# A change to a kernel

A Trainium2 kernel in raw Bass. Each change is traced through the code before it is run; then its result is given, and at the end why.

## The inputs

From the reference program:

~~~python
D_MODEL = 1024
BATCH = 1
SEQ = 1024
DEPTH = 1
DEC_BATCH = 8
DEC_SEQ = 1
PAST_LEN = 8192
PAGE_SIZE = 128
CONV_DIM = D_MODEL // 2
CONV_WIDTH = 31
RET_HEADS = 4
RET_QK_DIM = 128
RET_V_DIM = 256
RET_QK_WIDTH = RET_HEADS * RET_QK_DIM
RET_V_WIDTH = RET_HEADS * RET_V_DIM
RET_CHUNK = 128
FFN_DIM = 4 * D_MODEL
ROPE_BASE = 10000.0
EPS = 1e-6
IN_SIZES = (CONV_DIM, CONV_DIM, RET_QK_WIDTH, RET_QK_WIDTH, RET_V_WIDTH, RET_V_WIDTH, D_MODEL, D_MODEL)
IN_COLS = sum(IN_SIZES)
IN_SPLITS = [int(s) for s in np.cumsum(IN_SIZES)[:-1]]
kernel_name = "gated_conformer_retention_decoder_step"
_drawn_inputs = setup_inputs
def setup_inputs(seed: int = 0) -> dict:
    key = jax.random.key(seed)
    ks = jax.random.split(key, 20)
    f32 = jnp.float32
    def nrm(k, shape, scale):
        return jax.random.normal(k, shape, f32) * scale
    def gain(k, n):
        return 1.0 + nrm(k, (DEPTH, n), 0.02)
    return {
        "x_prompt": nrm(ks[0], (BATCH, SEQ, D_MODEL), 1.0),
        "x_sample": nrm(ks[1], (DEC_BATCH, DEC_SEQ, D_MODEL), 1.0),
        "cache_conv": nrm(ks[2], (DEPTH, DEC_BATCH, CONV_WIDTH - 1, CONV_DIM), 0.5),
        "state_ret": nrm(ks[3], (DEPTH, DEC_BATCH, RET_HEADS, RET_QK_DIM, RET_V_DIM), 0.5),
        "norm_mix_pre": gain(ks[4], D_MODEL),
        "norm_mix_post": gain(ks[5], D_MODEL),
        "w_in": nrm(ks[6], (DEPTH, D_MODEL, IN_COLS), D_MODEL ** -0.5),
        "w_dw": nrm(ks[7], (DEPTH, CONV_WIDTH, CONV_DIM), CONV_WIDTH ** -0.5),
        "b_dw": nrm(ks[8], (DEPTH, CONV_DIM), 0.01),
        "conv_ln_w": gain(ks[9], CONV_DIM),
        "conv_ln_b": nrm(ks[10], (DEPTH, CONV_DIM), 0.01),
        "w_conv_out": nrm(ks[11], (DEPTH, CONV_DIM, D_MODEL), CONV_DIM ** -0.5),
        "w_ret_out": nrm(ks[12], (DEPTH, RET_V_WIDTH, D_MODEL), RET_V_WIDTH ** -0.5),
        "w_o": nrm(ks[13], (DEPTH, D_MODEL, D_MODEL), D_MODEL ** -0.5),
        "norm_ffn_pre": gain(ks[14], D_MODEL),
        "norm_ffn_post": gain(ks[15], D_MODEL),
        "w_ffn_up": nrm(ks[16], (DEPTH, D_MODEL, FFN_DIM), D_MODEL ** -0.5),
        "w_ffn_down": nrm(ks[17], (DEPTH, FFN_DIM, D_MODEL), FFN_DIM ** -0.5),
    }
def setup_inputs(seed=0):
    import zlib
    import numpy as np
    out = dict(_drawn_inputs(seed))
    spreads = {}
    factors = {'norm_mix_post': 3.626,
     'b_dw': 5.328,
     'conv_ln_w': 12.313,
     'conv_ln_b': 23.229,
     'norm_ffn_pre': 12.868,
     'norm_ffn_post': 17.837}
    for name, (base, spread) in spreads.items():
        noise = np.random.default_rng([zlib.crc32(name.encode()), seed]).standard_normal(out[name].shape)
        drawn = base * np.exp(spread * noise) if base else spread * noise
        out[name] = __import__('jax').numpy.asarray(drawn.astype(out[name].dtype))
    for name, factor in factors.items():
        out[name] = (out[name] * factor).astype(out[name].dtype)
    return out
~~~

## The kernel

This version passes the check below. Parts that the changes do not touch are left out, as marked.

~~~python
from contextlib import ExitStack
import numpy as np
import concourse.bass as bass
from concourse import mybir
F32 = mybir.dt.float32
F32R = mybir.dt.float32r
ALU = mybir.AluOpType
ACT = mybir.ActivationFunctionType
P = 128
D_MODEL = 1024
SEQ = 1024
DEC = 8
T = SEQ + DEC
CHUNKS = 3
CH = T // CHUNKS
KT = D_MODEL // P
# ... lines 17 to 39 left out
UNITS = FFN // P // 2
GROUPS = UNITS // QK
UPV = UNITS - DIRECT
NV = UPV + UNITS
# ... lines 44 to 48 left out
G_XSTAT = 0
# ... lines 50 to 62 left out
def build(nc, xT, wseq, vecs, wdwT, cacheT, s_in, rope, mask_d, ident_d,
# ... lines 64 to 68 left out
    with ExitStack() as ctx:
# ... lines 70 to 118 left out
        xsq, _ = place("xsq", [P, CHUNKS, KT * CH], F32, a_E)
# ... lines 120 to 131 left out
        ones, _ = place("ones", [P, P])
# ... lines 133 to 158 left out
        ps = ctx.enter_context(nc.psum_tensor("ps", [P, 8, 512], F32))
        B6, B7 = ps[:, 6, :], ps[:, 7, :]
        def pset(g, n=CH):
            return ps[:, 3 * (g % 2):3 * (g % 2) + 3, 0:n]
        def pch(g, c):
            return ps[:, 3 * (g % 2) + c, 0:CH]
# ... lines 165 to 179 left out
        ps_free = [sem("ps_free0"), sem("ps_free1")]
# ... lines 181 to 184 left out
        x_one = sem("x_one")
        x_st = sem("x_st")
        x_ln = sem("x_ln")
        x_rs = sem("x_rs")
        x_sc = sem("x_sc")
# ... lines 190 to 297 left out
        E_FFN = E_WOB + 2 * CHUNKS + 2
# ... lines 299 to 302 left out
        while len(BANKS) < NV:
            a_, b_, c_ = BANKS[-1]
            BANKS.append((c_, a_, b_))
        def step_done(v, i):
            return 2 * (STEPS * v + i) + 2
# ... lines 308 to 310 left out
        def evicted(e, v, name):
            if v < UPV and name in EV_UP_A:
                e.wait_ge(ev_a, 4 * v + EV_UP_A[name])
            elif v < UPV:
# ... lines 315 to 351 left out
            x, kh, th = X_OF[i]
            hi, lo = (t[:, KHALVES[kh], HALVES[th]][:, ks, :] for t in ((fx_h, fx_l), (tx_h, tx_l))[x])
            return e.tensor_tensor(lo, src[:, ks, :], hi.bitcast(F32), ALU.subtract)
        def taken(e, g, shift=0):
            e.wait_ge(ps_free[g % 2], shift + (g // 2 + 1))
        def free_set(pe, g, shift=0):
# ... lines 358 to 363 stand in the diff
        block = ctx.enter_context(nc.Block())
        @block.sync
        def _(sp):
            for i in (0, 2):
                sp.dma_start(x_in[:, 2 * i:2 * i + 2, 0:CH], xT[:, 2 * i:2 * i + 2, 0:CH]).then_inc(x0_ld[i], 16)
            for i in range(2):
# ... lines 370 to 386 left out
            def store_quads(u):
                g, j = divmod(u, QK)
                sp.wait_ge(u_lo, u + 1)
                sp.dma_start(qscr[g, :, :, j, :].rearrange("s p n -> p s n"), quad_h[:].bitcast(F32)).then_inc(st_q[u % 2], 16)
                sp.dma_start(uscr[g, 3:7, :, j, :].rearrange("s p n -> p s n"), hq_rows(u, 4, 8)
                             ).then_inc(st_q[u % 2], 16)
            def load_operand(g, k):
                if g == 1 and k < 2:
                    lo_made(sp, 0, k + 2)
                elif g > 1:
                    lo_made(sp, g - 1, k)
                sp.dma_start(staged_h(g, k), uscr[g, OP_SLOT[SPLIT[k]]]).then_inc(stg_ld[k], 16)
            def load_quads(g, i):
# ... lines 400 to 402 left out
                sp.wait_ge(pm, step_done(UPV + QK * g - 1, i))
# ... lines 404 to 407 left out
            store_quads(0)
            for v in range(NV):
                d = v - UPV
                p, g = d % 4, d // 4
                if v + 1 < NV:
# ... lines 413 to 423 left out
                if v in H_STORE:
                    sp.wait_ge(h_dve, CHUNKS)
                    sp.wait_ge(h_pool, CHUNKS)
                    k = 2 * H_STORE.index(v)
# ... lines 428 to 437 left out
                        stored(sp, u)
                        quads_stored(sp, u)
                    load_operand(0, 2)
                    load_operand(0, 3)
                if v >= UPV - 1 and p == 3 and v + 1 < NV:
                    for i in range(2, 5):
# ... lines 444 to 451 stand in the diff
                if d == 2:
                    store_quads(UNITS - 1)
                if d >= 0 and p == 1 and g + 1 < GROUPS:
                    if g + 2 == GROUPS:
                        stored(sp, UNITS - 2)
                        stored(sp, UNITS - 1)
# ... lines 458 to 464 left out
                if v == NV - 3:
# ... lines 466 to 468 left out
            sp.wait_ge(pm, step_done(NV - 1, 0))
# ... lines 470 to 489 left out
        def _(pool):
            pool.memset(zero[:], 0.0).then_inc(z_init, 1)
            pool.wait_ge(z_init, 1)
            def split(s, n, loads, used, hi=None, lo=None):
# ... lines 494 to 498 left out
                pool.tensor_tensor(hi, raw[:, s, :], zero[:, 0:1].broadcast_to([P, SLOT]), ALU.add
# ... lines 500 to 519 left out
            def add_x(c):
                cs = slice(c * CH, (c + 1) * CH)
                pool.wait_ge(m_sc, 2 * c + 2)
                pool.tensor_tensor(h_res[:, 4:8, cs], mix[:, 4:8, cs], h_res[:, 4:8, cs], ALU.add
# ... lines 524 to 530 left out
            for c in range(CHUNKS):
# ... lines 532 to 543 left out
            for v in range(NV):
                for i in range(STEPS):
                    low(v, i)
            for t in range(2):
# ... lines 548 to 551 left out
                pool.tensor_tensor(f, f, hms[:, ts].unsqueeze(1).broadcast_to([P, KT - YD, HT]), ALU.mult
# ... lines 553 to 556 left out
                pool.tensor_tensor(f, f, x, ALU.add).then_inc(y_pool, 1)
        @block.tensor
        def _(pe):
# ... lines 560 to 564 left out
            def tile_mms(place_, sub, xs, k, g, first, last, chunks=range(CHUNKS), w=W):
                for n, (a, b) in enumerate(PARTS):
                    for c in chunks:
                        out = pe.matmul(pch(g, c), w[a][:, place_, sub * P:(sub + 1) * P],
                                        xs[b][:, k, c * CH:(c + 1) * CH],
                                        start=(first and n == 0), stop=(last and n == 2))
                return out
            def group8(g, slot, xs, gshift=0, sshift=0, between=None, before=None):
                free_set(pe, g, gshift)
                for half in range(2):
                    pe.wait_ge(w_split, sshift + (slot + half + 1))
                    for sub in range(SLOT_TILES):
# ... lines 577 to 579 left out
                        out = tile_mms((slot + half) % HL, sub, xs, k, g, k == 0, k == KT - 1)
# ... lines 581 to 584 left out
            def stat_group(g, src, n, sem_):
                free_set(pe, g)
                for c in range(CHUNKS):
                    for j in range(n):
                        out = pe.matmul(pch(g, c), ones[:], src(j, c), start=(j == 0), stop=(j == n - 1))
                out.then_inc(sem_, 1)
            pe.wait_ge(c_init, 1)
            def x_stat(c, k, first, last):
                if c < 2:
# ... lines 594 to 600 stand in the diff
                for k in range(a, b):
                    if c == 0 and k % SLOT_TILES == 0:
                        pe.wait_ge(w_split, t + 2 * (k // SLOT_TILES) + 1)
                    if t == 0:
                        pe.wait_ge(xn_hi, c * KT + k + 1)
                        pe.wait_ge(xn_lo, c * KT + k + 1)
                    out = tile_mms(k // SLOT_TILES, k % SLOT_TILES, XN, k, G_U + t, k == 0, k == KT - 1,
# ... lines 608 to 614 left out
            for k in range(4, KT):
                out = pe.matmul(pch(G_XSTAT, 1), ones[:], xsq[:, 1, k * CH:(k + 1) * CH], start=False, stop=(k == KT - 1))
# ... lines 617 to 645 left out
            def chunk_a(p, n, col):
# ... lines 647 to 649 left out
                for h in range(2):
                    pe.matmul(B6[:, h * RC:(h + 1) * RC], kt_b[:, h, :], qk[p][:, h, bass.ds(col, RC)],
                              start=True, stop=True)
                for h in range(2):
                    pe.transpose(B6[:, (2 + h) * RC:(3 + h) * RC], kt_b[:, h, :], ident[:])
# ... lines 655 to 657 left out
            def chunk_b(p, n, col):
                pe.wait_ge(vt_rdy, n + 1)
                pe.wait_ge(pk_rdy, n * 3 + 3)
                for h in range(2):
                    for e in range(2):
                        o = B6[:, (2 * h + e) * RC:(2 * h + e + 1) * RC]
# ... lines 664 to 680 left out
            def ret_slot(p, g, slot, xs, k0, ktiles, u, c, gshift, sshift):
# ... lines 682 to 685 left out
                for half in range(2):
                    for sub in (2 * half, 2 * half + 1):
                        k = k0 + sub
                        out = tile_mms(slot % HL, sub, xs, k, g, k == 0, k == ktiles - 1)
                    if half == 0:
                        chunk_a(p, n, c * RC)
                    else:
                        last = out
                return last, n
# ... lines 695 to 713 left out
            pe.wait_ge(rope_done, 2 * CHUNKS)
# ... lines 715 to 721 left out
            def out_stats(p, turn):
                def between(k):
# ... lines 724 to 729 left out
                    elif i == 1:
# ... lines 731 to 733 left out
                    pe.matmul(ps[:, 6 + i % 2, 0:CH], ones[:], osq[:, i % 2, 0:CH],
                              start=True, stop=True).then_inc(on_st, 1)
                return between
            qkv(1, out_stats(0, {i + 2: i for i in range(2 * CHUNKS)}))
            pe.wait_ge(rope_done, 4 * CHUNKS)
            taken(pe, G_QKV[1] + 6)
            pe.wait_ge(v_smp, 1)
            v_decode(1)
            with pe.Fori(0, 2) as i:
                for t in range(2):
# ... lines 744 to 751 left out
                    for j in range(2):
                        last = decode_out(g, j, j, n - 1 + j)
                    last.then_inc(mm, 1)
# ... lines 755 to 783 left out
            def mix_stat(c):
# ... lines 785 to 789 left out
                pe.matmul(ps[:, 6 + c % 2, 0:CH], ones[:], gbuf[:, 3, c * CH:(c + 1) * CH],
                          start=True, stop=True).then_inc(m_st, 1)
            for c in range(CHUNKS):
                for half in range(2):
                    g = G_WOB + 2 * c + half
                    free_set(pe, g)
                    for m in range(2):
                        for k in range(KT):
# ... lines 798 to 800 left out
                            for n, (a, b) in enumerate(PARTS):
                                sub = k % SLOT_TILES
                                out = pe.matmul(pch(g, m), (wo_h, wo_l)[a][:, slot, sub * P:(sub + 1) * P],
# ... lines 804 to 809 left out
            def up_mms(c, g, k, slot, first, last):
                for n, (a, b) in enumerate(PARTS):
                    out = pe.matmul(pch(g, c), DIRECT_W[slot][a][:, (k % SLOT_TILES) * P:(k % SLOT_TILES + 1) * P],
                                    FX[b][:, k, c * CH:(c + 1) * CH],
                                    start=(first and n == 0), stop=(last and n == 2))
# ... lines 815 to 830 left out
            for j in range(2):
                g = G_FFN + 2 + j
                free_set(pe, g)
                for half in range(2):
                    pe.wait_ge(w_split, S_FFN + 4 + 2 * j + half + 1)
                    for k in range(QK * half, QK * half + QK):
                        for c in range(CHUNKS):
# ... lines 838 to 840 left out
            def bank_ready(v, i, s):
                if i == 0 and v == 0:
                    taken(pe, G_FFN + 2)
                elif i == 0:
                    evicted(pe, v - 1, "e5")
                elif i == 1 and v == 0:
                    taken(pe, G_FFN + 3)
                elif i == 1:
                    evicted(pe, v - 1, "e7")
                elif i == 2 and v:
                    evicted(pe, v - 1, "e2")
                elif i == 3:
                    evicted(pe, v, "e1")
                elif i == 4:
                    evicted(pe, v, "e3")
                elif i == 5:
                    evicted(pe, v, "e4")
                elif i == 6:
                    evicted(pe, v, "e6b" if s else "e6a")
            def product(v, i, between=None):
# ... lines 861 to 867 left out
                if v >= UPV and (v - UPV) % 4 == 0:
                    if i in SPLIT:
                        lo_made(pe, (v - UPV) // 4, SPLIT.index(i))
# ... lines 871 to 885 left out
            def h_stat(t):
# ... lines 887 to 890 left out
                for s in range(2):
                    out = pe.matmul(ps[:, 6 + s, 0:HC], ones[:], hms[:, t * HT + s * HC:t * HT + (s + 1) * HC],
                                    start=True, stop=True)
                out.then_inc(h_st, 1)
            def f_ones(row, first, last, n):
                for s in range(2):
                    out = pe.matmul(ps[:, 2 * n + s, 0:HC], ones[:], hq_g[:, row, s * HC:(s + 1) * HC],
                                    start=first, stop=last)
# ... lines 899 to 905 left out
            for v in range(NV):
                for i in range(STEPS):
                    product(v, i, first_half_ones if (v, i) == (NV - 1, STEPS - 2) else None)
# ... lines 909 to 911 left out
            evicted(pe, NV - 1, "e2")
            f_ones(4, True, False, BANKS[NV - 1][1])
            f_ones(6, False, False, BANKS[NV - 1][1])
            pe.wait_ge(f_sq, 10)
            f_ones(7, False, True, BANKS[NV - 1][1]).then_inc(f_st, 1)
        @block.scalar
        def _(act):
            def rsqrt_mean(src, n, ln_sem, rs_sem, count):
                act.activation(src, src, ACT.Ln, bias=eps_b[:], scale=1.0 / n).then_inc(ln_sem, 1)
                act.wait_ge(ln_sem, count)
                return act.activation(src, src, ACT.Exp, scale=-0.5).then_inc(rs_sem, 1)
# ... lines 923 to 929 left out
            act.sem_inc(o_out, 1)
            act.sem_inc(ss_st[0], 16)
            act.sem_inc(ss_st[1], 16)
            def x_square(c, a, b, ld, sq):
                act.wait_ge(ld, 16)
                act.activation(xsq[:, c, a * CH:b * CH].rearrange("p (k n) -> p k n", k=b - a),
# ... lines 936 to 942 stand in the diff
            def x_hi(c, a, b):
# ... lines 944 to 957 stand in the diff
            x_square(0, 4, 6, x0_ld[2], x0_sq)
            x_square(1, 0, 4, x1_ld[0], x_sq)
            act.wait_ge(c_init, 3)
            x_rms(0)
            first_hi(0)
            x_hi(0, 0, 3)
# ... lines 964 to 974 left out
            act.wait_ge(x_st, CHUNKS)
            act.dma_start(rope0[:], rope[0]).then_inc(tab_ld[0], 16)
            for j in range(CT):
                g = G_U + 2 * j
                act.wait_ge(mm, done(S_U + 4 * j + 1))
                if j:
                    taken(act, g - 1)
                act.activation(t3(sgt[:]), pset(g), ACT.Sigmoid).then_inc(ps_free[g % 2], 1)
            def qkv_out(p):
                for t in range(8):
                    g = G_QKV[p] + t
                    act.wait_ge(mm, done(S_QKV[p] + 2 * t + 1))
                    if t == 0 and p == 0:
                        act.wait_ge(xn_lo, CHUNKS * KT)
                    if t >= 4:
                        act.wait_ge(rope_done, 2 * CHUNKS * p + CHUNKS * (1 + (t - 4) // 2))
                    if (p, t) == (1, 7):
                        act.activation(v1[:, 3, SEQ:T], pch(g, CHUNKS - 1)[:, CH - DEC:CH], ACT.Copy).then_inc(v_smp, 1)
                        act.activation(v1[:, 3, 0:2 * CH].rearrange("p (c n) -> p c n", c=2), pset(g)[:, 0:2, :],
                                       ACT.Copy)
                        act.activation(v1[:, 3, 2 * CH:SEQ], pch(g, CHUNKS - 1)[:, 0:CH - DEC], ACT.Copy
# ... lines 996 to 1011 left out
            act.wait_ge(rope_done, 2 * CHUNKS)
# ... lines 1013 to 1015 left out
            for j in range(CT):
                if j < CT - 1:
                    act.wait_ge(ln_xc, j + 1)
                else:
                    taken(act, G_LNM)
# ... lines 1021 to 1030 left out
            rsqrt_mean(pset(G_LNV), CONV_DIM, ln_ln, ln_rs, 1)
            for j in range(CT):
                if j < CT - 1:
                    act.wait_ge(ln_n, j + 1)
                else:
                    taken(act, G_LNV)
# ... lines 1037 to 1039 left out
            taken(act, G_LNM + 1)
# ... lines 1041 to 1046 left out
            def chunk_io(p, n, b, u, pe_done):
# ... lines 1048 to 1059 left out
                act.dma_start(v_bc[:], vscr[p, bass.ds(b, 1), :].broadcast_to([P, 2 * DV])
                              ).then_inc(vb_ld, 16)
            def chunk_out(p, n, b, u):
# ... lines 1063 to 1066 left out
                act.activation(vv[p][:, :, bass.ds(b * RC, RC)], B6.rearrange("p (a n) -> p a n", a=4),
# ... lines 1068 to 1072 left out
            def gb_out(m):
# ... lines 1074 to 1076 left out
                else:
                    taken(act, G_BO[m - 3])
                act.activation(t3(gbuf[:, GATE[m % 3], :]), pset(G_GB[m]), ACT.Sigmoid
                               ).then_inc(ps_free[G_GB[m] % 2], 1)
            def ret_tail(p, last_group):
# ... lines 1082 to 1084 left out
                taken(act, last_group)
                for w in range(2):
                    act.wait_ge(ss_st[w], 16 + 16 * (DEC // 2) * (p + 1))
                def square(i):
                    if 6 * p + i >= 2:
                        act.wait_ge(on_st, 6 * p + i - 1)
                    h, c = divmod(i, CHUNKS)
# ... lines 1092 to 1096 left out
                for i in range(2 * CHUNKS):
                    act.wait_ge(on_st, 6 * p + i + 1)
                    rsqrt_mean(ps[:, 6 + i % 2, 0:CH], DV, on_ln, on_rs, 6 * p + i + 1)
                    if i + 2 < 2 * CHUNKS:
# ... lines 1101 to 1107 left out
            act.wait_ge(rope_done, 2 * CHUNKS)
# ... lines 1109 to 1119 left out
            act.wait_ge(rope_done, 4 * CHUNKS)
# ... lines 1121 to 1244 left out
            def staged_hi(g, k):
                act.wait_ge(stg_ld[k], 16 * (g + 1))
                act.wait_ge(pm, step_done(UPV + QK * g - 1, SPLIT[k]))
# ... lines 1248 to 1253 left out
            def h_root(t):
                act.wait_ge(h_st, t + 1)
                act.activation(two(hms[:, HALVES[t]]), pair(3), ACT.Square,
                               bias=eps15_b[:], scale=EPS ** 0.5 / D_MODEL).then_inc(h_cp, 1)
# ... lines 1258 to 1260 left out
            def up_unit(v):
                u = v + DIRECT
                a, b, c = BANKS[v]
                def stat(n):
                    if 1 <= v <= 4 and n in H_TURN:
                        h_square(4 * (v - 1) + H_TURN.index(n))
                act.wait_ge(pm, step_done(v, 0))
# ... lines 1268 to 1280 left out
                act.wait_ge(pm, step_done(v, 2))
# ... lines 1282 to 1286 left out
                act.wait_ge(pm, step_done(v, 3))
# ... lines 1288 to 1302 left out
                act.wait_ge(pm, step_done(v, 6))
# ... lines 1304 to 1314 left out
            def down_unit(v):
                d = v - UPV
                p, g = d % 4, d // 4
                last = v == NV - 1
# ... lines 1319 to 1329 left out
                if v == NV - 2:
# ... lines 1331 to 1334 left out
                if last:
# ... lines 1336 to 1341 left out
                if v == NV - 2:
                    down_square(4, 0, 2, 1)
                    down_square(6, 2, 4, 1)
                if last:
# ... lines 1346 to 1350 left out
                if last:
# ... lines 1352 to 1375 left out
            for v in range(UPV, NV):
                down_unit(v)
            v = NV - 1
# ... lines 1379 to 1393 left out
        def _(dve):
            steps = [0]
            def step(instruction):
                instruction.then_inc(dve_c, 1)
                steps[0] += 1
                dve.wait_ge(dve_c, steps[0])
            dve.memset(ones[:], 1.0).then_inc(c_init, 1)
# ... lines 1401 to 1405 left out
            step(dve.memset(u_ext[:, :, 0:HIST], 0.0))
            x_first = x_in[:, :, 0:CH]
            def sq_add(c, a, n):
                q = xsq[:, c, :].rearrange("p (k n) -> p k n", k=KT)
                return dve.tensor_tensor(q[:, a:a + n], q[:, a:a + n], q[:, a + n:a + 2 * n], ALU.add)
            first = xsq[:, 0, :].rearrange("p (k n) -> p k n", k=KT)
            for i in (1, 3):
                dve.wait_ge(x0_ld[i], 16)
                step(dve.tensor_tensor(first[:, 2 * i:2 * i + 2], x_first[:, 2 * i:2 * i + 2],
                                       x_first[:, 2 * i:2 * i + 2], ALU.mult))
                dve.wait_ge(x0_sq, (i + 1) // 2)
                step(sq_add(0, 2 * i - 2, 2))
                sq_add(0, 2 * i - 2, 1).then_inc(x_one, 1)
            def half_sum(c, half):
                dve.wait_ge(x_sq, 2 * c + half - 1)
                step(sq_add(c, 4 * half, 2))
                return sq_add(c, 4 * half, 1)
            half_sum(1, 0).then_inc(x_one, 1)
            dve.wait_ge(cst_ld, 48)
# ... lines 1425 to 1431 stand in the diff
                for k in range(a, b):
                    dve.wait_ge(xn_hi, c * KT + k + 1)
                    dve.scalar_tensor_tensor(xn_l[:, k, cs], x_in[:, k, cs], vec[:, V_PRE + k:V_PRE + k + 1],
                                             xn_h[:, k, cs].bitcast(F32), ALU.mult, ALU.subtract).then_inc(xn_lo, 1)
            for c in range(CHUNKS):
                dve.wait_ge(x_rs, c + 1)
                if c == 0:
                    x_scale(0, 0, 2)
                    x_scale(0, 2, 4)
                    x_lo(0, 0, 3)
# ... lines 1442 to 1455 stand in the diff
            def tap(j, k, shift=0, i=None):
                for half in range(2):
                    bank = ps[:, 6 + half, :]
                    idx = k if i is None else i
                    u_ = (u_ext[:, j, k + HALF * half:k + HALF * (half + 1)] if i is None
                          else u_ext[:, j, bass.ds(i + HALF * half, HALF)])
# ... lines 1462 to 1465 left out
                    if i is None and k == 0:
                        out = dve.tensor_scalar(bank, u_, w_, vec[:, V_BDW + j:V_BDW + j + 1], ALU.mult, ALU.add)
                    else:
                        dst = conv[:, j, HALF * half:HALF * (half + 1)] if (i is None and k == TAPS - 1) else bank
                        out = dve.scalar_tensor_tensor(dst, u_, w_, bank, ALU.mult, ALU.add)
# ... lines 1471 to 1485 left out
            for j in range(CT):
                g = G_U + 1 + 2 * j
                dve.wait_ge(mm, done(S_U + 4 * j + 3))
                taken(dve, g - 1)
                dve.tensor_tensor(t3(u_ext[:, j, HIST:HIST + T]), pset(g), t3(sgt[:]), ALU.mult
                                  ).then_inc(ps_free[g % 2], 1)
                taken(dve, g)
                dve.tensor_copy(hist[:, j, :, HIST], u_ext[:, j, HIST + SEQ:HIST + T]).then_inc(h_done, 1)
                dve.wait_ge(h_done, 2 * j + 1)
                step(dve.tensor_tensor(hprod[:], hist[:, j], wdw[:, j, :].unsqueeze(1).broadcast_to([P, DEC, TAPS]),
                                       ALU.mult))
                step(dve.reduce_sum(conv[:, j, SEQ:T], hprod[:], mybir.AxisListType.X))
                dve.tensor_scalar(conv[:, j, SEQ:T], conv[:, j, SEQ:T], vec[:, V_BDW + j:V_BDW + j + 1], None,
                                  ALU.add).then_inc(h_done, 1)
                taps((14, 14, 14, 13)[j])
            def rotate(p, w):
                taken(dve, G_QKV[p] + 2 * w)
                taken(dve, G_QKV[p] + 2 * w + 1)
                for c in range(CHUNKS):
                    cs = slice(c * CH, (c + 1) * CH)
                    first, second = vv[p][:, 2 * w, cs], vv[p][:, 2 * w + 1, cs]
                    if 2 * p + w + c > 0:
                        dve.wait_ge(rope_done, CHUNKS * (2 * p + w) + c)
                    cos, sin = rtab[p][:, 2 * w, cs], rtab[p][:, 2 * w + 1, cs]
                    for k, (a, b) in enumerate(((first, cos), (second, sin), (second, cos), (first, sin))):
                        out = dve.tensor_tensor(rtmp[p][:, k, :], a, b, ALU.mult)
                    out.then_inc(rope_p, 1)
                    dve.wait_ge(rope_p, 2 * CHUNKS * p + CHUNKS * w + c + 1)
                    for h in range(2):
# ... lines 1515 to 1517 left out
                        out = dve.tensor_tensor(qk[p][64:128, 2 * w + h, cs], rtmp[p][hs, 2, :], rtmp[p][hs, 3, :],
                                                ALU.add)
                    out.then_inc(rope_done, 1)
            dve.wait_ge(tab_ld[0], 16)
            dve.wait_ge(xn_hi, CHUNKS * KT)
# ... lines 1523 to 1526 left out
            for t in range(4):
                g = G_G[0] + t
                dve.wait_ge(g_sg, t + 1)
                dve.tensor_tensor(t3(gbuf[:, t, :]), pset(g), t3(gbuf[:, t, :]), ALU.mult
# ... lines 1531 to 1533 left out
            def tile_sum(row, tiles, j, n):
                dve.wait_ge(ln_sum, n)
                first = tiles[:, 0, 0:T] if j == 1 else ma[:, row, :]
                dve.tensor_tensor(ma[:, row, :], first, tiles[:, j, 0:T], ALU.add).then_inc(ln_sum, 1)
# ... lines 1538 to 1546 left out
            for j in range(CT):
                dve.scalar_tensor_tensor(t3(conv[:, j, :]), pset(G_LNM), -1.0 / CONV_DIM, t3(conv[:, j, :]),
                                         ALU.mult, ALU.add
# ... lines 1550 to 1554 left out
            for j in range(CT):
                dve.tensor_tensor(t3(conv[:, j, :]), t3(conv[:, j, :]), pset(G_LNV), ALU.mult
                                  ).then_inc(ln_n if j < CT - 1 else ps_free[G_LNV % 2], 1)
            for j in range(CT):
                dve.wait_ge(ln_sg, j + 1)
                dve.tensor_scalar(conv[:, j, :], conv[:, j, :], vec[:, V_LNW + j:V_LNW + j + 1],
                                  vec[:, V_LNB + j:V_LNB + j + 1], ALU.mult, ALU.add).then_inc(ln_z, 1)
                dve.wait_ge(ln_z, j + 1)
                dve.tensor_tensor(conv[:, j, :], conv[:, j, :], u_ext[:, j, 0:T], ALU.mult).then_inc(ln_y, 1)
# ... lines 1564 to 1567 left out
            def chunk(p, n, b, u, loads):
                dve.wait_ge(ret_a, n + 1)
                dve.tensor_tensor(p_b[:], B6[:, 0:2 * RC].rearrange("p (h n) -> p h n", h=2),
                                  mask[:].unsqueeze(1).broadcast_to([P, 2, RC]), ALU.mult).then_inc(pk_rdy, 1)
                for h in range(2):
                    dve.tensor_scalar(kt_b[:, h, :], B6[:, (2 + h) * RC:(3 + h) * RC],
                                      float(GAMMA[2 * p + h] ** RC), None, ALU.mult).then_inc(pk_rdy, 1)
# ... lines 1575 to 1577 left out
                for h in range(2):
                    hs = slice(h * DV, (h + 1) * DV)
                    dve.tensor_scalar(v_bc[:, hs], v_bc[:, hs], qk[p][:, 2 + h, bass.ds(b + SEQ, 1)], None,
                                      ALU.mult).then_inc(s_kv, 1)
                dve.wait_ge(s_kv, n * 2 + 2)
                for h in range(2):
                    hs = slice(h * DV, (h + 1) * DV)
                    out = dve.scalar_tensor_tensor(s_dec[:, u % 2, hs], s_dec[:, u % 2, hs], float(GAMMA[2 * p + h]),
                                                   v_bc[:, hs], ALU.mult, ALU.add)
# ... lines 1587 to 1589 left out
                for h in range(2):
                    out = dve.scalar_tensor_tensor(state[:, h, :], state[:, h, :], float(GAMMA[2 * p + h] ** RC),
                                                   B7[:, h * DV:(h + 1) * DV], ALU.mult, ALU.add)
                out.then_inc(s_upd, 1)
            def normed_outputs(p):
                def square_sum(i):
                    dve.wait_ge(on_sq, 6 * p + i + 1)
                    dve.tensor_tensor(osq[:, i % 2, 0:CH], osq[:, i % 2, 0:CH], osq[:, i % 2, CH:2 * CH], ALU.add
                                      ).then_inc(on_ad, 1)
                def norm(i):
                    if i + 1 < 2 * CHUNKS:
                        square_sum(i + 1)
                    h, c = divmod(i, CHUNKS)
                    dve.wait_ge(on_rs, 6 * p + i + 1)
                    o = vv[p][:, 2 * h:2 * h + 2, c * CH:(c + 1) * CH]
                    dve.tensor_tensor(o, o, ps[:, 6 + i % 2, 0:CH].unsqueeze(1).broadcast_to([P, 2, CH]), ALU.mult
                                      ).then_inc(on_n, 1)
                def gate(t):
                    dve.tensor_tensor(vv[p][:, t, :], vv[p][:, t, :], gbuf[:, t, :], ALU.mult).then_inc(ro_g, 1)
# ... lines 1609 to 1613 left out
                for i in range(2 * CHUNKS):
                    norm(i)
                    if i in (CHUNKS, CHUNKS + 1):
                        dve.wait_ge(on_n, 6 * p + CHUNKS)
                        gate(i - CHUNKS)
                dve.wait_ge(on_n, 6 * p + 2 * CHUNKS)
# ... lines 1620 to 1627 left out
            with dve.Fori(0, NRC // 2) as i:
                for u in range(2):
# ... lines 1630 to 1636 left out
                    dve.tensor_tensor(tile_, pset(g), tile_, ALU.mult).then_inc(ps_free[g % 2], 1)
# ... lines 1638 to 1643 left out
            with dve.Fori(0, NRC // 4) as i:
                for u in range(4):
                    c = i * 4 + u
                    chunk(1, c + NRC, c, u, i * 32 + (16 * (u // 2) + 16 + 16 * (DEC // 2)))
                    if u % 2:
# ... lines 1649 to 1654 left out
                        dve.tensor_tensor(tile_, pset(g), tile_, ALU.mult).then_inc(ps_free[g % 2], 1)
            normed_outputs(1)
            def merge(m):
# ... lines 1658 to 1663 left out
                dve.tensor_tensor(ma[:, m, :], ma[:, m, :], gbuf[:, 1, :], ALU.add).then_inc(mg_rdy, 1)
# ... lines 1665 to 1675 left out
            with dve.Fori(0, 2) as i:
                for u in range(2):
                    dve.wait_ge(wo_sq, i * 2 + (u + 1))
                    dve.wait_ge(wo_sum, i * 2 + (u + 2))
                    dve.tensor_tensor(gbuf[:, 3, :], gbuf[:, 3, :], gbuf[:, 1 + u, :], ALU.add).then_inc(wo_sum, 1)
            def wob_sum(c, half):
                dve.wait_ge(wo_sq, 4 + 2 * c + half + 1)
                for m in range(2):
                    dve.wait_ge(wo_sum, 6 + 4 * c + 2 * half + m)
                    dve.tensor_tensor(gbuf[:, 3, c * CH:(c + 1) * CH], gbuf[:, 3, c * CH:(c + 1) * CH],
                                      gbuf[:, 1 + half, m * CH:(m + 1) * CH], ALU.add).then_inc(wo_sum, 1)
            def m_norm(c):
                cs = slice(c * CH, (c + 1) * CH)
                dve.wait_ge(m_rs, c + 1)
                for half in (1, 0):
                    t = mix[:, 4 * half:4 * half + 4, cs]
                    dve.tensor_tensor(t, t, ps[:, 6 + c % 2, 0:CH].unsqueeze(1).broadcast_to([P, 4, CH]), ALU.mult
                                      ).then_inc(m_sc, 1)
                dve.wait_ge(m_sc, 2 * c + 2)
                dve.tensor_tensor(h_res[:, 0:4, cs], mix[:, 0:4, cs], h_res[:, 0:4, cs], ALU.add).then_inc(h_dve, 1)
            def fx_lo_part(c):
                cs = slice(c * CH, (c + 1) * CH)
                for k in range(KT):
                    dve.wait_ge(fx_hi, c * KT + k + 1)
                    dve.scalar_tensor_tensor(fx_l[:, k, cs], h_res[:, k, cs], vec[:, V_FPRE + k:V_FPRE + k + 1],
                                             fx_h[:, k, cs].bitcast(F32), ALU.mult, ALU.subtract).then_inc(fx_lo, 1)
# ... lines 1702 to 1754 left out
            def first_sums(v):
# ... lines 1756 to 1763 left out
                dve.tensor_tensor(sum_x[:], raw[:, 2, :], raw[:, 3, :], ALU.add).then_inc(s_op, 1)
# ... lines 1765 to 1775 left out
            def h_add(n):
# ... lines 1777 to 1779 left out
                if k:
                    dve.wait_ge(hs_ad, n)
                    dve.tensor_tensor(dst, pair(3), dst, ALU.add).then_inc(hs_ad, 1)
                else:
                    dve.tensor_copy(dst, pair(3)).then_inc(hs_ad, 1)
            def up_unit(v):
                u = v + DIRECT
                a, b, c = BANKS[v]
                def stat(n):
                    if 1 <= v <= 4 and n in H_TURN:
                        h_add(4 * (v - 1) + H_TURN.index(n))
                dve.wait_ge(pm, step_done(v, 1))
                evicted(dve, v, "e1")
                dve.tensor_tensor(two(hq_row(u, 0)), pair(b), two(hq_row(u, 0)), ALU.add).then_inc(ev_d, 1)
# ... lines 1794 to 1803 left out
                dve.wait_ge(pm, step_done(v, 4))
                evicted(dve, v, "e4")
                dve.tensor_tensor(two(hq_row(u, 2)), pair(c), two(hq_row(u, 2)), ALU.add).then_inc(ev_d, 1)
                stat(4)
                evicted(dve, v, "e3")
                for s in range(2):
                    dve.wait_ge(pm, step_done(v, 5) - 1 + s)
                    h3 = two(hq_row(u, 3))[:, s, :]
                    dve.tensor_tensor(h3, ps[:, 2 * a + s, 0:HC], h3, ALU.add).then_inc(ev_d, 1)
# ... lines 1813 to 1820 left out
            def down_unit(v):
                d = v - UPV
                p, g = d % 4, d // 4
                m1, m2 = 2 * p, 2 * p + 1
                a, b, c = BANKS[v]
                def add(m, t, n, after, fresh=False):
                    dst = two(fac[:, m, HALVES[t]])
                    dve.wait_ge(pm, after)
                    if fresh and g == 0:
                        dve.tensor_copy(dst, pair(n)).then_inc(ev_d, 1)
                    else:
                        dve.tensor_tensor(dst, pair(n), dst, ALU.add).then_inc(ev_d, 1)
# ... lines 1833 to 1840 left out
                add(m1, 0, a, step_done(v, 0), True)
                if p == 0:
                    staged_lo(g, 2, (1,))
                if v == UPV + 1:
                    hidden_sums(UNITS - 1)
                evicted(dve, v, "e1")
                add(m1, 0, b, step_done(v, 1))
                last_sum(v)
                if p == 3 and g + 1 < GROUPS:
# ... lines 1850 to 1857 stand in the diff
                    fold(2, 0, 2, 2)
                if v == NV - 1:
                    fold(6, 4, 2, 2)
                add(m2, 0, a, step_done(v, 3), True)
                if v == UPV + 1:
                    hidden_lo(UNITS - 2)
                if v == UPV + 2:
# ... lines 1865 to 1869 left out
                if v == NV - 2:
                    fold(4, 4, 2, 2)
                if v == NV - 1:
# ... lines 1873 to 1875 left out
                add(m2, 0, c, step_done(v, 4))
                evicted(dve, v, "e3")
                for s in range(2):
                    if v == NV - 1 and s == 1:
                        root_argument(0, 3)
                    dve.wait_ge(pm, step_done(v, 5) - 1 + s)
                    f = two(fac[:, m2, HALVES[1]])[:, s, :]
                    dve.tensor_tensor(f, ps[:, 2 * a + s, 0:HC], f, ALU.add).then_inc(ev_d, 1)
                if v + 1 < NV:
                    first_sums(v + 1)
                    add(m1, 1, a, step_done(v, 6), True)
            folds = [0]
            def fold(squares, row, shift, n):
                dve.wait_ge(f_sq, squares)
                dve.wait_ge(f_ad, folds[0])
                dve.tensor_tensor(hq_g[:, row:row + n, :], hq_g[:, row:row + n, :],
                                  hq_g[:, row + shift:row + shift + n, :], ALU.add).then_inc(f_ad, 1)
                folds[0] += 1
            def root_argument(t, n):
                dve.wait_ge(f_st, t + 1)
                dve.wait_ge(h_cp, t + 1)
                dve.scalar_tensor_tensor(pair(n), pair(n), 1.0 / D_MODEL, two(hms[:, HALVES[t]]),
                                         ALU.mult, ALU.add).then_inc(f_den, 1)
            reads = {}
            def out_norm(t, m, n, dst):
# ... lines 1901 to 1903 left out
                dve.scalar_tensor_tensor(pair(dst), two(fac[:, m, HALVES[t]]), vec[:, V_FPOST + m:V_FPOST + m + 1],
                                         pair(n), ALU.mult, ALU.mult).then_inc(y_n, 1)
            def out_residual(t, m, src):
# ... lines 1907 to 1909 left out
                dve.tensor_tensor(two(fac[:, m, HALVES[t]]), pair(src), two(x), ALU.add).then_inc(y_dve, 1)
# ... lines 1911 to 1915 left out
            for v in range(UPV, NV):
                down_unit(v)
            v = NV - 1
            a, b, c = BANKS[v]
            out_norm(0, 0, 3, c)
            out_residual(0, 0, c)
            dve.wait_ge(pm, step_done(v, 6))
            f = two(fac[:, KT - 2, HALVES[1]])
            dve.tensor_tensor(f, pair(a), f, ALU.add).then_inc(ev_d, 1)
            out_norm(0, 1, 3, c)
# ... lines 1926 to 1934 stand in the diff
            out_norm(1, 0, b, 3)
            out_norm(1, 1, b, a)
            out_residual(1, 0, 3)
            out_norm(1, 2, b, c)
            out_residual(1, 1, a)
            out_norm(1, 3, b, 3)
# ... lines 1941 to 1945 left out
    half = DK // 2
# ... lines 1947 to 1959 left out
def weight_stream(w_in, w_conv, w_ret, w_o, w_up, w_down):
# ... lines 1961 to 1964 left out
    n_gb = n_ga + D_MODEL
# ... lines 1966 to 1977 left out
        half = DK // 2
# ... lines 1979 to 2011 left out
def kernel(x_prompt, x_sample, cache_conv, state_ret, norm_mix_pre, norm_mix_post, w_in, w_dw, b_dw,
# ... lines 2013 to 2023 left out
    ins = {
# ... lines 2025 to 2032 left out
        "mask": np.triu(np.ones((RC, RC), np.float32)),
# ... lines 2034 to 2050 left out
    y = got["yT"].transpose(2, 1, 0).reshape(T, D_MODEL)
# ... lines 2052 to 2056 left out
~~~

## The check

Each version is built for the chip and then run in the instruction-level simulator with its race detector on. The run must end, and the outputs must be finite and agree with the reference within bounds. A version can fail by a data race, a semaphore race, a deadlock, NaN or inf, wrong values, a read of memory that it has not written, or a refusal by the build. The simulator fills memory that was never written with NaN and refuses most reads of bytes that still belong to an earlier tile. The race detector takes semaphore waits and drains, with what follows from them, as order. Queue order serves between TensorE's matmuls and transposes, except in the row-tile case below; on another engine it does not order a compute instruction's write after an earlier compute instruction's read, whatever the distance. It also counts as data races, when nothing orders them, two engines on one PSUM bank and 32-partition quadrant, reads included; two matmuls from different row tiles of one tiling mode into one bank and quadrant; and two Pool instructions in which different Q7 cores both read or both write the same 16 partitions, the cores being counted from each operand's start partition. A wait on an engine's compute instruction covers its earlier compute instructions. Most reads of SBUF or PSUM bytes last written under another tensor's name are refused, padding included.

## Change 1, to the kernel above

~~~diff
--- before.py
+++ after.py
@@ -358,6 +358,9 @@
             if g >= 2:
                 taken(pe, g - 2, shift)
         YD = 5
+        def x_stat_bank(c):
+            return pch(G_XSTAT, c) if c < CHUNKS - 1 else B6[:, 0:CH]
+        SCALED = ((0, 2, 4), (0, 4), (0, 2, 4, 6))
         GATE = (0, 2, 3)
         RINGS = ((w_h[:, 0, :], w_l[:, 0, :]), (w_h[:, 1, :], w_l[:, 1, :]), (w2_h[:], w2_l[:]))
         DIRECT_W = RINGS + ((w3_h[:], w3_l[:]),)
@@ -444,8 +447,10 @@
                         load_quads(g + 1, i)
                 if d < 0:
                     store_unit(v + 1)
-                if d < -1:
+                if d < -2:
                     store_quads(v + 1)
+                if d == -1:
+                    store_quads(v)
                 if d == 1:
                     store_unit(UNITS - 1)
                     store_quads(UNITS - 2)
@@ -594,7 +599,7 @@
                     pe.wait_ge(x_one, 2 * c + (2 if k else 1))
                 else:
                     pe.wait_ge(x_one, 4)
-                out = pe.matmul(pch(G_XSTAT, c), ones[:], xsq[:, c, k * CH:(k + 1) * CH], start=first, stop=last)
+                out = pe.matmul(x_stat_bank(c), ones[:], xsq[:, c, k * CH:(k + 1) * CH], start=first, stop=last)
                 if last:
                     out.then_inc(x_st, 1)
             def first_mms(c, t, a, b):
@@ -936,7 +941,7 @@
                                x_in[:, a:b, c * CH:(c + 1) * CH], ACT.Square).then_inc(sq, 1)
             def x_rms(c):
                 act.wait_ge(x_st, c + 1)
-                rsqrt_mean(pch(G_XSTAT, c), D_MODEL, x_ln, x_rs, c + 1)
+                rsqrt_mean(x_stat_bank(c), D_MODEL, x_ln, x_rs, c + 1)
             def first_hi(s):
                 act.wait_ge(raw_ld[s], 16)
                 act.activation((w_h, wc_h)[s % 2][:, s // 2, :], raw[:, s, :], ACT.Copy).then_inc(fw_hi, 1)
@@ -944,14 +949,10 @@
                 if c == 0:
                     act.wait_ge(cst_ld, 48)
                 for k in range(a, b):
-                    if c == 0 and k in (0, 2, 4):
-                        act.wait_ge(x_sc, 1 + k // 2)
-                    elif k % 4 == 0:
-                        half = 2 * c + k // 4
-                        if half < 2 * CHUNKS - 1:
-                            act.wait_ge(x_sc, half + 2)
-                        else:
-                            taken(act, G_XSTAT)
+                    if (c, k) == (CHUNKS - 1, KT - 2):
+                        taken(act, G_XSTAT)
+                    elif k in SCALED[c]:
+                        act.wait_ge(x_sc, sum(map(len, SCALED[:c])) + SCALED[c].index(k) + 1)
                     act.activation(xn_h[:, k, c * CH:(c + 1) * CH], x_in[:, k, c * CH:(c + 1) * CH],
                                    ACT.Copy, scale=vec[:, V_PRE + k:V_PRE + k + 1]).then_inc(xn_hi, 1)
             x_square(0, 0, 2, x0_ld[0], x0_sq)
@@ -1425,7 +1426,7 @@
             def x_scale(c, a, b):
                 xs = x_in[:, a:b, c * CH:(c + 1) * CH]
                 last = c == CHUNKS - 1 and b == KT
-                dve.tensor_tensor(xs, xs, pch(G_XSTAT, c).unsqueeze(1).broadcast_to([P, b - a, CH]), ALU.mult
+                dve.tensor_tensor(xs, xs, x_stat_bank(c).unsqueeze(1).broadcast_to([P, b - a, CH]), ALU.mult
                                   ).then_inc(ps_free[G_XSTAT % 2] if last else x_sc, 1)
             def x_lo(c, a, b):
                 cs = slice(c * CH, (c + 1) * CH)
@@ -1442,14 +1443,20 @@
                     x_scale(0, 4, 8)
                     x_lo(0, 3, 8)
                     step(half_sum(2, 0))
-                else:
+                elif c == 1:
                     x_scale(c, 0, 4)
                     x_scale(c, 4, 8)
                     x_lo(c, 0, 4)
-                    if c == 1:
-                        step(half_sum(2, 1))
-                        q = xsq[:, 2, :].rearrange("p (k n) -> p k n", k=KT)
-                        dve.tensor_tensor(q[:, 0], q[:, 0], q[:, 4], ALU.add).then_inc(x_one, 1)
+                    step(half_sum(2, 1))
+                    q = xsq[:, 2, :].rearrange("p (k n) -> p k n", k=KT)
+                    dve.tensor_tensor(q[:, 0], q[:, 0], q[:, 4], ALU.add).then_inc(x_one, 1)
+                    x_lo(c, 4, 8)
+                else:
+                    x_scale(c, 0, 2)
+                    x_scale(c, 2, 4)
+                    x_lo(c, 0, 4)
+                    x_scale(c, 4, 6)
+                    x_scale(c, 6, 8)
                     x_lo(c, 4, 8)
             HALF = SEQ // 2
             cursor = [0]
@@ -1850,8 +1857,9 @@
                     staged_lo(g + 1, 0)
                 if v == NV - 1:
                     fold(5, 0, 2, 2)
+                add(m2, 1, c, step_done(v, 2), True)
+                if v == NV - 1:
                     fold(5, 0, 1, 1)
-                add(m2, 1, c, step_done(v, 2), True)
                 if p == 3 and g + 1 < GROUPS:
                     staged_lo(g + 1, 1, (0,))
                 if v == NV - 2:
@@ -1926,9 +1934,9 @@
             evicted(dve, v, "e7")
             out_norm(0, 2, 3, a)
             out_residual(0, 1, c)
+            root_argument(1, b)
             out_norm(0, 3, 3, c)
             out_residual(0, 2, a)
-            root_argument(1, b)
             out_norm(0, 4, 3, a)
             out_residual(0, 3, c)
             out_residual(0, 4, a)
~~~

### Trace

1. Hunks in order.
   - New helpers: `x_stat_bank(c)` keeps chunks 0 and 1 in banks 0 and 1 and puts chunk 2 in `B6[:, 0:CH]`. `SCALED` lists the start k of each scaling piece.
   - Sync: `store_quads(v + 1)` runs only for d < -2, and `store_quads(v)` runs at d == -1. Touches `quad_h`, `hq_rows`, `qscr`, `uscr`, `st_q`, `u_lo`.
   - PE `x_stat`, ACT `x_rms` and DVE `x_scale` use the new bank.
   - ACT `x_hi`: waits on `x_sc` are computed from `SCALED`; the wait on `ps_free[0]` stands at (c, k) == (CHUNKS - 1, KT - 2).
   - DVE start loop: chunk 2 is scaled in four pieces, with `x_lo(2, 0, 4)` between pairs.
   - DVE `down_unit`: at NV-1, `fold(5, 0, 1, 1)` moves behind the add of m2, half 1.
   - DVE tail: `root_argument(1, b)` moves two calls earlier.

2. Shapes of the new bank. CH = 1032/3 = 344. `B6[:, 0:CH]` is [128, 344] F32, 1376 bytes, inside one 2 KiB bank. PE writes it and ACT and DVE access it, which the Trainium skill's PSUM page permits for fp32. It belongs to the same tensor `ps`, so the name does not change. `B6` is defined before the helper.

3. Does anything write or read bank 6 before or beside the chunk 2 statistic? The chain is: PE `x_stat(2, ...)` waits `x_one` 4 and increments `x_st`; ACT waits `x_st` 3, runs Ln in place, waits `ln_sem`, and runs Exp with `x_rs`; DVE waits `x_rs` 3 and reads. Each pair of engines has a wait, so no two are on bank 6 together. `start=first` starts the matmul group, so old data does not enter. The PE matmuls for chunk 1, k from 4, name `pch(G_XSTAT, 1)`, which is still `x_stat_bank(1)`. The calls of `x_stat` for chunk 2 are in left-out lines, but they pass through the edited function.

4. The next writer of bank 6 in the printed lines is the DVE `tap`, `bank = ps[:, 6 + half, :]`. Is its write ordered after the four `x_scale` reads? Queue order on DVE does not serve. Before `taps(...)` with j = 0 stand `taken(dve, g)`, `dve.wait_ge(h_done, 1)` and two `step(...)` calls, each waiting on `dve_c` for its own DVE instruction. A wait on an instruction covers the earlier ones, so the reads are complete. ACT's Exp write is covered by `x_rs` 3. Closed by `step(dve.reduce_sum(...))`.

5. Counts of `x_sc`. Chunk 0 scales [0,2), [2,4), [4,8): values 1, 2, 3. Chunk 1: 4, 5. Chunk 2: [0,2) gives 6, [2,4) gives 7, [4,6) gives 8, and [6,8) has b == KT and increments `ps_free[0]`. In `x_hi`, chunk 0 with k 0, 2, 4 waits 1, 2, 3. Chunk 1 with k 0, 4 waits 3+0+1 = 4 and 5. Chunk 2 with k 0, 2, 4 waits 6, 7, 8. At k = 6 the first branch holds: (2, 6) with KT-2 = 6, and `taken(act, 0)` waits `ps_free[0]` 1. Odd k follow their even neighbour. Every ACT read of scaled `x_in` is covered. The total of `ps_free[0]` stays one for this group, so later `taken` values hold.

6. Can chunk 2 lock up? DVE issues the scales for 6 and 7, then `x_lo(2, 0, 4)` waits `xn_hi` 17 to 20. ACT makes those after `x_sc` 6 and 7, already issued. ACT then waits 8 at k = 4; DVE finishes `x_lo` k = 3 on `xn_hi` 20 and issues [4,6) and [6,8). `x_lo(2, 4, 8)` waits 21 to 24, which ACT gives. No cycle. ACT reads k 0 and 1 while DVE writes k 2 and 3, and k 4 and 5 while DVE writes k 6 and 7: different bytes.

7. PE group 2 reuses banks 0 to 2 and needs `ps_free[0]` 1. That increment now comes after `x_lo(2, 0, 4)`, which depends only on ACT. Any PE wait on `x_sc` for chunks 0 and 1 would use 3 and 5, unchanged values. Chunk 1's branch keeps its order: scale, scale, low, `step(half_sum(2, 1))`, the `x_one` increment, low.

8. Sync stores. FFN is 4096, so UNITS is 16. QK is 4 from the halves of KT. The printed stores, units to UPV and then UNITS-1, agree with UPV = 14. Before: quads 1 to 13 at v = 0 to 12. After: v = 0 to 11 stores 1 to 12, v = 12 stores none, v = 13 stores 13, then 14 at d = 1 and 15 at d = 2. None is missed or doubled, and each parity of `st_q` still rises in unit order.

9. Does the later store of 13 hang? At v = 13, d = -1, p = 3, g = -1, so the block of `load_quads(0, i)` comes first with `sp.wait_ge(pm, step_done(13, i))` for i in 2 to 4. A cycle would need PE's steps of v = 13 to need quad 13 stored. The printed user is later: `hidden_lo(UNITS - 2)` at v = 15. The body of ACT and DVE `up_unit` at v = 13 is partly left out, so a `quads_stored` wait there is not visible.

10. The other place is `quads_stored(sp, u)` before `load_operand(0, 2)`. Its range of u and its v are left out. Group 0 reads only the data of units 0 to 3. Groups 1 and 2 have no printed wait of their own, so the range may reach 11 or more. If it included 13 at v = 13 the queue would block itself; the printed lines do not show this. The overwriter of `quad_h` still has to wait for `st_q`, and `store_quads` still waits `u_lo` 14 before its reads.

11. Fold at NV-1. `fold(5, 0, 2, 2)` then the add on `step_done(v, 2)`, then `fold(5, 0, 1, 1)`. The counter `folds[0]` advances in the same order and the second fold waits `f_ad` for the first. PE step 2 waits for `evicted(pe, v - 1, "e2")`, an earlier unit, and the ones-matmuls between products come at step STEPS-2, after step 2. `ev_d` order is unchanged. No cycle.

12. `root_argument(1, b)` now precedes `out_norm(0, 3, 3, c)`. It reads `pair(b)` after `f_st` 2. The half 0 norms use pairs 3, c and a, never b. `f_st` 2 needs `f_sq` 10 and the fac additions, all issued by DVE earlier, the last being m = KT-2 before `out_norm(0, 1, ...)`. ACT root work on `pair(b)` can overlap DVE on 3, a and c: other banks. `f_den` is a separate count, so `y_n` and `y_dve` numbering does not move. A new cycle would need squares waiting on `y_dve` 3 or `y_n` 4, and no printed line has that.

13. Weighing. The riskiest new access is the DVE tap write on bank 6 after the scale reads, closed by the `step` waits. The remaining doubt is a hang in the sync queue at v = 13, resting on left-out waits. Nothing printed produces a fault, so the forecast is that the version passes.

Verdict before the run: it passes the check (chance of passing: 73 in 100).

### Result

The version passed the check. It also gave the right result on a Trainium2 chip.

## Why change 1 passed

A near version failed with a data race:

~~~text
PsumBankConflict: PSUM bank conflict (core 0): PE WRITE(ps) and the earlier DVE READ(ps) both use PSUM bank 2, partitions 0-31, and nothing orders them: the earlier instruction is DVE instruction #46 and engine PE is only synchronized with DVE instructions through #44.
Prior Instruction I-12732 : DVE TensorTensor out=[dt.float32@x_in_55_set+6880:[[8256, 128], [1032, 2], [1, 344]]] in=[dt.float32@x_in_55_set+6880:[[8256, 128], [1032, 2], [1, 344]], dt.float32@ps_set+1024:[[4096, 128], [0, 2], [1, 344]]] op=AluOpType.mult  update:S[ps_free0]++1
[cut]
~~~

From that version to this one:

~~~diff
--- before.py
+++ after.py
@@ -359,4 +359,6 @@
                 taken(pe, g - 2, shift)
         YD = 5
+        def x_stat_bank(c):
+            return pch(G_XSTAT, c) if c < CHUNKS - 1 else B6[:, 0:CH]
         SCALED = ((0, 2, 4), (0, 4), (0, 2, 4, 6))
         GATE = (0, 2, 3)
@@ -598,5 +600,5 @@
                 else:
                     pe.wait_ge(x_one, 4)
-                out = pe.matmul(pch(G_XSTAT, c), ones[:], xsq[:, c, k * CH:(k + 1) * CH], start=first, stop=last)
+                out = pe.matmul(x_stat_bank(c), ones[:], xsq[:, c, k * CH:(k + 1) * CH], start=first, stop=last)
                 if last:
                     out.then_inc(x_st, 1)
@@ -940,5 +942,5 @@
             def x_rms(c):
                 act.wait_ge(x_st, c + 1)
-                rsqrt_mean(pch(G_XSTAT, c), D_MODEL, x_ln, x_rs, c + 1)
+                rsqrt_mean(x_stat_bank(c), D_MODEL, x_ln, x_rs, c + 1)
             def first_hi(s):
                 act.wait_ge(raw_ld[s], 16)
@@ -1425,5 +1427,5 @@
                 xs = x_in[:, a:b, c * CH:(c + 1) * CH]
                 last = c == CHUNKS - 1 and b == KT
-                dve.tensor_tensor(xs, xs, pch(G_XSTAT, c).unsqueeze(1).broadcast_to([P, b - a, CH]), ALU.mult
+                dve.tensor_tensor(xs, xs, x_stat_bank(c).unsqueeze(1).broadcast_to([P, b - a, CH]), ALU.mult
                                   ).then_inc(ps_free[G_XSTAT % 2] if last else x_sc, 1)
             def x_lo(c, a, b):
~~~

The easiest place to break was the last scaling of chunk 2. The new order issues `x_lo(c, 0, 4)` before `x_scale(c, 4, 6)` and `x_scale(c, 6, 8)`, so a PE wait on the first low parts no longer covers every read of the statistic.

The near version kept it in bank 2. Its message names DVE #46: `x_in` offset 6880 = 6·1032 + 688, the k 6 and 7 scale of chunk 2, reading `ps` at 1024 = 2·512. PE is synchronized only through #44, likely the k = 3 low part. The PE instruction is likely of the second `G_U + t` group, which as an even-numbered group would reuse banks 0 to 2; its order is left out.

`return pch(G_XSTAT, c) if c < CHUNKS - 1 else B6[:, 0:CH]`, used by PE, ACT and DVE, moves the late reads to bank 6. In banks 0 and 1 the statistic reads of chunks 0 and 1 precede the k = 3 low part of the same chunk. The kernel before the change issued `x_scale(c, 4, 8)` ahead of all of chunk 2's low parts, which likely protected bank 2 there.

Bank 6 is next written, in printed lines, by `tap`, after `step(...)` waits that cover the scales. The deciding rule, from the check's text and the message, is that two engines on one bank and quadrant need an order.

The trace in hindsight. Steps 3 and 4 closed the use of bank 6 and support the pass, but the reason for leaving bank 2 was missed.

Step 7 is false about the wait in "PE group 2 reuses banks 0 to 2 and needs `ps_free[0]` 1". In the near version PE wrote bank 2 while synchronized with DVE only through #44, before #46, the instruction that carries `ps_free0`. The waits printed in `first_mms` are on `w_split`, `xn_hi` and `xn_lo`, and the order of its calls is left out, so the claim was a guess.

Step 13 therefore named the tap write as riskiest and missed that only the move to bank 6 keeps PE's reuse of bank 2 clear of the late scale reads. Steps 9 and 10 left a hang at v = 13 open on left-out waits; the passing run settles that it does not happen.

To carry over. When part of a PSUM read is moved behind instructions whose semaphores PE waits on, check whether those waits still cover the last read of the bank before PE reuses it, or whether the data has moved to another bank.
